# A change to a kernel

A Trainium2 kernel in Tile. Each change is traced through the code before it is run; then its result is given, and at the end why.

## The inputs

From the reference program:

~~~python
D_MODEL = 1024
BATCH = 1
SEQ = 512
DEPTH = 2
N_MIXERS = 3
MEM_LEN = 256
DA_HEADS = 8
DA_HEAD_DIM = 64
DA_QBLOCK = 128
ROPE_THETA = 10000.0
POOL_WINDOWS = (2, 4, 8, 16)
POOL_GROUPS = len(POOL_WINDOWS)
POOL_GROUP_DIM = D_MODEL // POOL_GROUPS
RET_HEADS = 4
RET_QK_DIM = D_MODEL // RET_HEADS
RET_V_DIM = 2 * RET_QK_DIM
RET_CHUNK = 128
XA_HEADS = 4
XA_HEAD_DIM = D_MODEL // XA_HEADS
D_FF = 2816
DEEPNORM_ALPHA = (2 * DEPTH) ** 0.25
DEEPNORM_BETA = (8 * DEPTH) ** -0.25
LN_EPS = 1e-5
N_DA = len(range(0, DEPTH, N_MIXERS))
N_POOL = len(range(1, DEPTH, N_MIXERS))
N_RET = len(range(2, DEPTH, N_MIXERS))
kernel_name = "hybrid_diffattn_pool_retention_deepnorm"
_drawn_inputs = setup_inputs
def setup_inputs(seed: int = 0) -> dict:
    key = jax.random.key(seed)
    ks = jax.random.split(key, 24)
    f32 = jnp.float32
    D, F = D_MODEL, D_FF
    nrm = lambda k, shape, std: jax.random.normal(k, shape, f32) * std
    x = nrm(ks[0], (BATCH, SEQ, D), 1.0)
    mem = nrm(ks[1], (BATCH, MEM_LEN, D), 1.0)
    offset = jax.random.randint(ks[2], (BATCH, 1), 0, 4096, dtype=jnp.int32)
    positions = (jnp.arange(SEQ, dtype=jnp.int32)[None, :] + offset).astype(jnp.int32)
    ffn_w_in = nrm(ks[3], (DEPTH, 2, D, 2 * F), D ** -0.5)
    ffn_w_out = nrm(ks[4], (DEPTH, 2, F, D), F ** -0.5 * DEEPNORM_BETA)
    ln_g = 1.0 + nrm(ks[5], (DEPTH, 4, D), 0.02)
    ln_b = nrm(ks[6], (DEPTH, 4, D), 0.02)
    da_w_qkv = nrm(ks[7], (N_DA, D, 3 * DA_HEADS * 2 * DA_HEAD_DIM), D ** -0.5)
    da_w_o = nrm(ks[8], (N_DA, DA_HEADS * 2 * DA_HEAD_DIM, D),
                 (DA_HEADS * 2 * DA_HEAD_DIM) ** -0.5 * DEEPNORM_BETA)
    da_lam_q = nrm(ks[9], (N_DA, 2, DA_HEAD_DIM), 0.1)
    da_lam_k = nrm(ks[10], (N_DA, 2, DA_HEAD_DIM), 0.1)
    da_subln_g = 1.0 + nrm(ks[11], (N_DA, 2 * DA_HEAD_DIM), 0.02)
    pool_w = nrm(ks[12], (N_POOL, POOL_GROUPS, POOL_GROUP_DIM, POOL_GROUP_DIM),
                 POOL_GROUP_DIM ** -0.5 * DEEPNORM_BETA)
    pool_b = nrm(ks[13], (N_POOL, POOL_GROUPS, POOL_GROUP_DIM), 0.02)
    pool_scale = 1.0 + nrm(ks[14], (N_POOL, D), 0.02)
    ret_w_qkvg = nrm(ks[15], (N_RET, D, 2 * RET_HEADS * RET_QK_DIM + 2 * RET_HEADS * RET_V_DIM),
                     D ** -0.5)
    ret_w_o = nrm(ks[16], (N_RET, RET_HEADS * RET_V_DIM, D),
                  (RET_HEADS * RET_V_DIM) ** -0.5 * DEEPNORM_BETA)
    xa_wq = nrm(ks[17], (DEPTH, D, D), D ** -0.5)
    xa_wkv = nrm(ks[18], (DEPTH, D, 2 * D), D ** -0.5)
    xa_wo = nrm(ks[19], (DEPTH, D, D), D ** -0.5 * DEEPNORM_BETA)
    return {"x": x, "mem": mem, "positions": positions,
            "ffn_w_in": ffn_w_in, "ffn_w_out": ffn_w_out, "ln_g": ln_g, "ln_b": ln_b,
            "da_w_qkv": da_w_qkv, "da_w_o": da_w_o, "da_lam_q": da_lam_q,
            "da_lam_k": da_lam_k, "da_subln_g": da_subln_g,
            "pool_w": pool_w, "pool_b": pool_b, "pool_scale": pool_scale,
            "ret_w_qkvg": ret_w_qkvg, "ret_w_o": ret_w_o,
            "xa_wq": xa_wq, "xa_wkv": xa_wkv, "xa_wo": xa_wo}
def setup_inputs(seed=0):
    import zlib
    import numpy as np
    out = dict(_drawn_inputs(seed))
    spreads = {}
    factors = {'da_lam_q': 8.0, 'da_subln_g': 23.537, 'pool_b': 4.029, 'pool_scale': 25.197}
    for name, (base, spread) in spreads.items():
        noise = np.random.default_rng([zlib.crc32(name.encode()), seed]).standard_normal(out[name].shape)
        drawn = base * np.exp(spread * noise) if base else spread * noise
        out[name] = __import__('jax').numpy.asarray(drawn.astype(out[name].dtype))
    for name, factor in factors.items():
        out[name] = (out[name] * factor).astype(out[name].dtype)
    return out
~~~

## The kernel

This version passes the check below. Parts that the changes do not touch are left out, as marked.

~~~python
import math
from contextlib import ExitStack, contextmanager, nullcontext
import numpy as np
import concourse.bass as bass
import concourse.tile as tile
from concourse import mybir
F32 = mybir.dt.float32
F32R = mybir.dt.float32r
I32 = mybir.dt.int32
AF = mybir.ActivationFunctionType
ALU = mybir.AluOpType
AX = mybir.AxisListType
PSUM = bass.MemoryType.PSUM
P = 128
D = 1024
S = 512
NT = S // P
KC = D // P
DFF = 2816
FC = DFF // P
DEPTH = 2
MEM = 256
ALPHA = (2 * DEPTH) ** 0.25
EPS = 1e-5
DA_H = 8
DA_DK = 64
XA_H = 4
WINDOWS = (2, 4, 8, 16)
LAM_INIT = 0.8 - 0.6 * math.exp(-0.3 * 0)
NEG = -float(2.0**100)
BAND = P + 16
LEAD, GAP = 6000, 900
MAIN = (
# ... lines 34 to 38 left out
W = dict(
# ... lines 40 to 43 left out
    last=1.0,
)
STEPS = (
# ... lines 47 to 49 left out
SC_ORDER = (0, 1, 2, 3)
HALVES = (slice(0, DA_DK), slice(DA_DK, P))
FFN_TURNS = (((0, 1, 2), ()), ((3, 4), (0, 1)), ((5, 6), (2, 3)), ((7, 8), (4, 5)), ((9, 10), (6, 7)))
FFN_LAST = (8, 9, 10)
GATES = {"xa": (0, 1)}
KEEP = 0
LAST = ((0, 0), (0, 1), (1, 0), (1, 1), (0, 2), (1, 2), (0, 3), (1, 3))
TURNS = ((1, 2), (0, 3))
APART, ROUND, LINE = {"ffn": 64, "da": 448, "pool": 64}, 512, 480
INV_FREQ_BITS = (
# ... lines 60 to 64 left out
def _two_pi_pieces():
    two_pi = 2.0 * math.pi
    pieces, rest = [], two_pi
    for bits in (11, 11, 11):
        e = math.floor(math.log2(abs(rest)))
        unit = 2.0 ** (e - bits + 1)
        c = math.floor(rest / unit) * unit
        pieces.append(c)
        rest -= c
    pieces.append(rest)
    return pieces
# ... lines 76 to 91 left out
WAIT = object()
def drain(units):
    for _ in units:
        pass
def few(units, n):
    for _ in range(n):
        next(units, None)
class Trunk:
    def __init__(self, tc, a, out, upto=8):
        self.tc, self.nc, self.a, self.out, self.upto = tc, tc.nc, a, out, upto
        self.side, self.late, self.gates = [], [], []
        self.ln_next_gb, self.kv_bufs = None, 8
        self.apart = APART["ffn"]
    def warm(self, tile, bank, n):
        for _ in range(n):
            self.nc.tensor.matmul(bank, tile[:, :P], tile[:, P:], start=True, stop=True)
    def split(self, hi, lo, src):
        return (
            self.nc.scalar.copy(hi, src),
            self.nc.vector.tensor_sub(lo, src, hi.bitcast(F32)),
        )
    def split_scaled(self, hi, lo, src, scale):
        self.nc.scalar.activation(hi, src, AF.Copy, scale=scale)
        self.nc.vector.scalar_tensor_tensor(
            lo, src, scale, hi.bitcast(F32), ALU.mult, ALU.subtract
        )
    def act(self, tag, shape=(P, S), dtype=F32R):
        return self.phase[tag].tile(list(shape), dtype, tag=tag, name=tag, bufs=self.bufs[tag])
    def pair(self, tag, shape=(P, S)):
        return self.act(tag, shape), self.act(tag, shape)
    def pool(self, name, **k):
        return self.tc.tile_pool(name=name, bufs=1, reuse_waits="tile", **k)
    def pad(self, ctx, nbytes):
        if nbytes:
            pool = ctx.enter_context(self.pool("pad"))
            pool.tile([P, nbytes // 4], F32, tag="pad", name="pad")
    def to_x(self, ctx):
        self.pad(ctx, ROUND - self.apart)
    def to_w(self, ctx):
        self.pad(ctx, self.apart)
    @contextmanager
    def phase_pool(self, gain, spare, **bufs):
        self.gain, self.spare, self.bufs, self.phase = gain, spare, bufs, {}
        with ExitStack() as ctx:
            for t in bufs:
                if t == "_x":
                    self.to_x(ctx)
                elif t == "_w":
                    self.to_w(ctx)
                else:
                    self.phase[t] = self.stage.get(t) or ctx.enter_context(self.pool(t))
            yield
    @contextmanager
    def stage_pools(self, w, raw, order):
        with ExitStack() as ctx:
            self.stage = {}
            for n in order:
                if n == "wh" == order[0]:
                    self.to_w(ctx)
                if n == "mem":
                    self.to_x(ctx)
                self.stage[n] = ctx.enter_context(self.pool(n))
            self.banks = {n: ctx.enter_context(self.pool(n, space=PSUM)) for n in ("px", "py", "yz")}
            self.w_bufs, self.raw_bufs, self.aux_turn = w, raw, 0
            self.raw_rows = 2 if raw == dict(raw=4) else 4
            yield
    def raw_tile(self, shape, tag="raw"):
        return self.stage[tag].tile([P] + list(shape), F32, tag=tag, name=tag, bufs=self.raw_bufs[tag])
    def mm(self, name):
        return self.mmp.tile([P, S], F32, tag="mm", name=name)
    def aux(self, name, tag=None):
        if tag is None:
            tag = list(self.banks)[self.aux_turn % 3]
            self.aux_turn += 1
        return self.banks[tag].tile([P, S], F32, tag=tag, name=name, bufs=2)
    def small(self, tag, shape=(P, 2)):
        return self.smallp.tile(list(shape), F32, tag=tag, name=tag)
    def tmp(self, tag, shape=(P, S)):
        return self.act(tag, shape, F32)
    def mm3(self, out, w, x, start, stop, again=False):
        mm = self.nc.tensor.matmul
        self.first_mm = mm(out, w[0], x[0], start=start, stop=False, skip_group_check=again)
        mm(out, w[0], x[1], start=False, stop=False, skip_group_check=again)
        self.last_mm = mm(out, w[1], x[0], start=False, stop=stop, skip_group_check=again)
        return 3 * max(107, out.shape[-1] * 0.42)
    def weave(self, main, side, gap, lead=0):
        self.clock, credit, weight = 0, -lead, 1.0
        for ns in main:
            ns = ns or 0
            self.clock += ns
            credit += ns
            while credit >= gap * weight:
                credit -= gap * weight
                weight = next(side, WAIT)
                if weight is WAIT:
                    credit, weight = 0, 1.0
                weight = weight or 1.0
        self.clock = float("inf")
        drain(side)
    def raw(self, shape, src):
        t = self.raw_tile(shape)
        self.nc.sync.dma_start(t, src)
        return t
    def raw_cols(self, w, c0, width=256):
        raw = self.raw_tile((8, 256))
        self.last_load = self.nc.sync.dma_start(
            raw[:, :, :width], w[:, c0 : c0 + width].rearrange("(k p) n -> p k n", p=P)
        )
        return raw
    def split_weights(self, hi, lo, src):
        if not self.gates:
            return self.split(hi, lo, src)
        gate = self.gates.pop(0)
        act, dve = self.turned if gate == NT and not self.late else self.ends[min(gate, NT - 1)]
        with self.tc.issue_after(act.ins):
            self.nc.scalar.copy(hi, src)
        with self.tc.issue_after(dve.ins):
            low = self.nc.vector.tensor_sub(lo, src, hi.bitcast(F32))
        if gate == 1:
            self.queue_behind(self.passes[2], low)
    def hl(self, shape, down=False):
        if "dl" in self.bufs:
            self.slot += 1
            if down or self.by_fours and self.slot % 4 == 0:
                n, near, far = 2 * S, self.apart // 4, (ROUND - self.apart) // 4
                views = []
                for tag, extra, at in (("dh", near, 0 if down else near), ("dl", far, far if down else 0)):
                    t = self.act(tag, (P, n + extra))[:, at : at + n]
                    views.append(t.rearrange("p (a b) -> p a b", a=shape[1]))
                return tuple(views)
        return (
            self.stage["wh"].tile(shape, F32R, tag="wh", name="wh", bufs=self.w_bufs),
            self.stage["wl"].tile(shape, F32R, tag="wl", name="wl", bufs=self.w_bufs),
        )
    def cols(self, raw, j):
        w = self.hl([P, 8, P])
        self.split_weights(w[0], w[1], raw[:, :, j * P : (j + 1) * P])
        return w
    def cols_rope(self, c0, wait=False):
        nc = self.nc
        w = self.hl([P, 8, P])
        raw = self.raw_block(self.a["da_w_qkv"][0][:, c0 : c0 + P].rearrange("(k p) n -> p k n", p=P))
        src = raw.rearrange("p a b -> p (a b)").rearrange("p (c h q e) -> p c q h e", h=2, q=2, e=16)
        hi, lo = (t.rearrange("p k (m q h e) -> p (k m) q h e", m=2, q=2, h=2) for t in w)
        nc.scalar.copy(hi, src)
        with self.tc.issue_after(self.turned[1].ins) if wait else nullcontext():
            for q in range(2):
                self.last_low = nc.vector.tensor_sub(
                    lo[:, :, q], src[:, :, q], hi[:, :, q].bitcast(F32)
                )
        return w
    def wide(self, raw):
        got = []
        for j in range(0, 8, 4):
            t = self.hl([P, 4, 256])
            self.split_weights(t[0], t[1], raw[:, j : j + 4])
            got += [(t[0][:, i], t[1][:, i]) for i in range(4)]
        return got
    def rows(self, w, k0, kn, c0, homes=None):
        got = []
        for k in range(0, kn, self.raw_rows):
# ... lines 253 to 264 left out
            for j in range(0, n, 2):
                t = self.hl([P, 2, S])
                self.split_weights(t[0], t[1], raw[:, j : j + 2])
                got += [(t[0][:, i], t[1][:, i]) for i in range(2)]
        return got
    def xs(self, k, t0=0, t1=S):
        h, j = divmod(k, 4)
        return self.xh[h][:, j, t0:t1], self.xl[h][:, j, t0:t1]
    def project(self, out, w, parts=((0, S),)):
        for t0, t1 in parts:
            for k in range(KC):
                yield self.mm3(
                    out[:, t0:t1],
                    (w[0][:, k], w[1][:, k]),
                    self.xs(k, t0, t1),
                    start=k == 0,
                    stop=k == KC - 1,
                )
    def load_gains(self, layer, i):
        got = [self.tmp(tag, (P, D)) for tag in self.gain]
        for t, n in zip(got, ("ln_g", "ln_b")):
            self.nc.sync.dma_start(t, self.a[n][layer, i][None].to_broadcast([P, D]))
        return got
    def begin_ln(self, layer, i, scale):
# ... lines 289 to 294 left out
        self.ln_sums = [
            self.smallp.tile([P, 2], F32, tag=f"sums{t}", name="sums", bufs=1) for t in range(NT)
        ]
        self.last_ln = layer * 4 + i + 1 == self.upto
        self.make_xt = not self.last_ln and self.ln_next != "pool"
        if self.make_xt:
            self.new_xt()
    def ln_add(self, t, half, scale, ps):
        X = self.X[t][:, half * S : (half + 1) * S]
        self.nc.vector.scalar_tensor_tensor(
            X, X, scale, ps, ALU.mult, ALU.add, accum_out=self.ln_sums[t][:, half : half + 1]
        )
    def ln_token(self, t):
# ... lines 308 to 317 left out
        y = [X[:, c] for c in cols]
        sq = self.act(self.spare, (P, D), mybir.dt.bfloat16)
        square = nc.scalar.activation(sq, X, AF.Square, bias=mean, accum_out=var)
        nc.scalar.activation(var, var, AF.Copy, scale=1.0 / D, bias=EPS * self.ln_scale**2)
# ... lines 322 to 335 left out
    def last_summed(self, c0, ps):
# ... lines 337 to 368 left out
        nc.vector.tensor_tensor(e["m0"], e["m0"], e["mean"], ALU.subtract)
        last = nc.vector.scalar_tensor_tensor(e["c"], e["d"], e["m0"], e["c"], ALU.mult, ALU.add)
        with self.tc.issue_after(last.ins):
            for y, c in zip(self.end_y, halves):
                nc.vector.scalar_tensor_tensor(y, X[:, c], e["mean"], g[:, c], ALU.add, ALU.mult)
# ... lines 374 to 378 left out
    def summed(self, half, t, scale, ps):
        self.ln_add(t, half, scale, ps)
        if self.late and (half, t) in TURNS:
            self.turn_late(len(self.late) - 1)
        if half:
            self.ln_token(t)
    def turn_late(self, wait=0):
        while self.late[wait:]:
            t = self.late.pop(0)
            for half in range(2):
                self.turn(t, half)
    def new_xt(self):
        self.xh = [self.xtp.tile([P, 4, S], F32R, tag="xh", name="xh") for _ in range(2)]
        self.xl = [self.xtp.tile([P, 4, S], F32R, tag="xl", name="xl") for _ in range(2)]
        self.factors = self.factor_views()
    def turn(self, t, half, tag="px"):
        bank = tag if "ra" in self.stage else self.turn_banks and self.turn_banks[half]
        pt = self.aux("pt", bank).rearrange("p (c n) -> p c n", c=4)
        c0 = half * S
# ... lines 398 to 407 left out
    def queue_behind(self, ins, first):
        info = mybir.DependencyInfo(mybir.DependencyClass.NoSync, mybir.DependencyReason.DATA)
        self.tc.add_manual_dep(ins.ins, first.ins.name, info, reason="queue_behind")
    def behind(self):
        return self.tc.issue_after(self.last_mm.ins)
    @contextmanager
    def after(self, group):
        with ExitStack() as ctx:
            for i in group:
                ctx.enter_context(self.tc.issue_after(i.ins))
            yield
    def transpose4(self, pt, blocks):
        self.turns = [self.nc.tensor.transpose(pt[:, j], b, self.ident) for j, b in enumerate(blocks)]
        self.last_turn = self.turns[-1]
    def to_tokens(self, parts, w, k0, kn, first, last, scale, homes=(None, None), ready=None):
        nc = self.nc
        ws, order = [None, None], LAST if last else sorted(LAST)
        self.sum_begins, self.sum_ends = [], []
        early = order[:3] if ready else ()
        def weights(half):
            if ws[half] is None:
                ws[half] = self.rows(w, k0, kn, half * S, homes[half])
        def some(ps, half, t, ks):
            o = slice(t * P, (t + 1) * P)
            for k in ks:
                h = parts[k]
                ns = self.mm3(
                    ps, (h[0][:, o], h[1][:, o]), ws[half][k], k == 0, k == kn - 1, bool(early)
                )
                if k == 0:
                    self.sum_begins.append(self.first_mm)
                yield ns
# ... lines 440 to 445 left out
            for turn in out_turns:
                self.queue_behind(turn, self.last_mm)
            yield from some(sums[2], *early[2], (ready - 1,))
        for n, (half, t) in enumerate(order):
            c = slice(half * S, (half + 1) * S)
            weights(half)
            if n < len(early):
                ps = sums[n]
                yield from some(ps, half, t, range(ready, kn))
            else:
                ps = self.mm("ps")
                yield from some(ps, half, t, range(kn))
            self.sum_ends.append(self.last_mm)
            if last:
                self.summed(half, t, scale if first else 1.0, ps)
            else:
                X = self.X[t][:, c]
                nc.vector.scalar_tensor_tensor(
                    X, X, scale if first else 1.0, ps, ALU.mult, ALU.add
                )
                yield None
    def ffn(self, layer, j, ln, beside=()):
        w_in, w_out = self.a["ffn_w_in"][layer, j], self.a["ffn_w_out"][layer, j]
        self.seven_of, self.factors = {}, self.factor_tiles()
        self.slot, self.by_fours = 0, True
        nc, n, beside = self.nc, len(FFN_TURNS), iter(beside)
        at_start = bool(self.load_rest)
        downs = {i: self.down(d, w_out, 2.0 * ALPHA if i == 1 else 1.0) for i, (_, d) in enumerate(FFN_TURNS) if d}
        def start(turn):
            ups = FFN_TURNS[turn][0]
            early = (2, 1, 1) if turn == 0 else (0, 0)
            rest = self.load_rest.pop if turn == 0 and at_start else lambda: lambda: None
            got = [self.up(w_in, u, lane, early[lane], rest() if lane == 0 else None) for lane, u in enumerate(ups)]
            for lane, g in enumerate(got):
                next(g)
                if lane == 1:
                    rest()()
            if turn > 1:
                next(downs[turn])
            return got + [downs[i] for i in downs if i == turn]
        works = start(0)
        if at_start:
            zeros = self.act("hb", (P, P + S), mybir.dt.bfloat16)
            nc.vector.memset(zeros, 0.0)
            idle = self.aux("idle", "yz")
            self.warm(zeros, idle, 7)
            for tag, half in (("px", 0), ("py", 1)):
                for t in self.late[:2]:
                    self.turn(t, half, tag)
# ... lines 495 to 506 left out
        next(works[0])
        act, dve = self.first_split
        if self.begins:
            for late, first in zip(self.begins, (act, dve)):
                self.queue_behind(late, first)
        second = self.second_factors()
# ... lines 513 to 520 left out
        for turn in range(n):
            behind, self.by_fours = turn == n - 1, turn == 0
            for step in range(1 if turn == 0 else 0, 9 if behind else 7):
                if turn == 0 and (step == 3 or step == 2 and at_start):
                    next(second)
                if step == 4:
# ... lines 527 to 535 left out
                if behind and step > 3:
                    few(beside, 2)
                for lane, w in enumerate(works[: None if not behind or step > 1 else -1]):
                    if not (at_start and turn == 0 and lane < 2 and step == 1):
                        next(w, None)
                    if turn == 0 and lane == 1 and step == 2 and at_start:
                        next(works[0])
                    if turn == 0 and lane == 0 and step == 2 and not at_start:
                        next(second)
                    if at_start and turn == 0 and lane == 0 and step == 3:
# ... lines 546 to 550 left out
    def factor_views(self):
        views = [t.rearrange("p a (b n) -> p (a b) n", n=2 * P) for t in self.xh + self.xl]
        got = [v[:, i : i + 4] for v in views for i in (0, 4)]
        return list(zip(got[:4], got[4:]))
    def factor_tiles(self):
        new = lambda: [self.act("xe", (P, 4, 2 * P)) for _ in range(3)]
        return self.factor_views() + list(zip(new(), new()))
    def second_factors(self):
        nc, F, H = self.nc, self.factors, 2 * P
        s1, a21, a11, a12 = (self.tmp("hb", (P, 4, H)) for i in range(4))
        s2 = self.tmp("sr", (P, 4, H))
        def sums():
            for r, (hi, lo) in zip((a11, a12), F):
                nc.vector.tensor_tensor(r, hi.bitcast(F32), lo.bitcast(F32), ALU.add)
# ... lines 565 to 567 left out
        def part(i, x, o=slice(0, H)):
            return self.split(F[i][0][:, :, o], F[i][1][:, :, o], x)
# ... lines 570 to 599 left out
    def up(self, w, u, lane, early, between):
        nc, H = self.nc, 2 * P
        def source(row, col):
            c0 = (col - 1) * DFF + u * H
            return w[(row - 1) * S : row * S, c0 : c0 + H].rearrange("(k p) n -> p k n", p=P)
        def load(tag, *block):
            t = self.raw_tile((4, H), tag)
            self.last_load = nc.sync.dma_start(t, source(*block))
            return t
        def more(t, *block):
            nc.gpsimd.dma_start(t, source(*block), accum_op=ALU.add)
        def operand(raw, *behind):
            v = self.hl([P, 4, H])
            with self.after([act for act, _ in behind]):
                hi = nc.scalar.copy(v[0], raw)
            with self.after([dve for _, dve in behind]):
                lo = nc.vector.tensor_sub(v[1], raw, v[0].bitcast(F32))
            splits.append((hi, lo))
            return v
        def product(ps, v, a, start=False, passes=False):
            if passes or between and start and a == 0:
                by_passes(ps, v, a)
                return
            x = self.factors[a]
            for j in range(2):
                o = slice(j * P, (j + 1) * P)
                for k in range(4):
                    self.mm3(
                        ps[:, j], (v[0][:, k, o], v[1][:, k, o]), (x[0][:, k], x[1][:, k]),
                        start and j == k == 0, j == 1 and k == 3, True,
                    )
        def by_passes(ps, v, a, which=range(3)):
            x = self.factors[a]
            halves = [(n, i, l) for n in range(8) for i, l in ((0, 0), (0, 1))]
            for group in ([halves[:8], halves[8:], [(n, 1, 0) for n in range(8)]][w] for w in which):
                for n, i, l in group:
                    j, k = divmod(n, 4)
                    self.last_mm = nc.tensor.matmul(
                        ps[:, j], v[i][:, k, j * P : (j + 1) * P], x[l][:, k],
                        start=n == i == l == 0, stop=n == 7 and i == 1, skip_group_check=True,
                    )
# ... lines 641 to 644 left out
        sp = lambda: self.tmp("ha" if third else "sp", (P, 2, H))
        yz = "py" if third else "yz"
        ra = load("ra", 1, 1)
        if between:
            between()
        rc = load("rc", 2, 1)
# ... lines 651 to 683 left out
        hr = self.tmp("hr", (P, 2, S))
# ... lines 685 to 734 left out
        elif third:
            self.waiting = u, hr
        else:
            self.seven_of[u] = self.seven(hr)
        yield
    def seven(self, hr):
        nc, H = self.nc, 2 * P
        a11, a12, a21, a22 = hr[:, 0, :H], hr[:, 1, :H], hr[:, 0, H:], hr[:, 1, H:]
        ha, hb = self.pair("ha", (P, 2, H)), self.pair("hb", (P, 5, H))
        self.split(ha[0], ha[1], hr[:, :, :H])
        sr = self.tmp("sr", (P, 4, H))
        s1, s2, s3, s4 = (sr[:, i] for i in range(4))
        nc.vector.tensor_tensor(s1, a22, a21, ALU.subtract)
        nc.vector.scalar_tensor_tensor(s2, s1, -1.0, a11, ALU.mult, ALU.subtract)
        nc.vector.scalar_tensor_tensor(s4, s2, -1.0, a12, ALU.mult, ALU.subtract)
        nc.vector.tensor_tensor(s3, a11, a21, ALU.subtract)
        self.split(hb[0][:, 1:], hb[1][:, 1:], sr)
        self.split(hb[0][:, 0], hb[1][:, 0], a22)
        return [tuple(t[:, i] for t in h) for h, m in ((ha, 2), (hb, 5)) for i in range(m)]
    def down(self, pairs, w, scale):
        nc = self.nc
        r0 = pairs[0] * 2 * P
        rows = w[r0 : r0 + 4 * P].rearrange("(k c p) n -> p c k n", c=2, p=P)
        def load(i, c, half):
            t = self.tmp(f"b{i}", (P, 2, S))
            nc.sync.dma_start(t, rows[:, c - 1, :, (half - 1) * S : half * S])
            return t
# ... lines 762 to 764 left out
        def operand(raw):
            t = self.hl([P, 2, S], True)
            self.split(t[0], t[1], raw)
            return [(t[0][:, i], t[1][:, i]) for i in range(2)]
        def more(t, x):
            nc.vector.tensor_tensor(t, t, x, ALU.add)
        def product(ps, b, a, ws, start=False):
            o = slice(b * P, (b + 1) * P)
            for c, e in ((0, 2 * P), (2 * P, S)):
                for k in range(2):
                    h, l = hs[k][a]
                    self.mm3(
                        ps[:, c:e], (h[:, o], l[:, o]), [w[:, c:e] for w in ws[k]],
                        start and c == k == 0, k == 1 and e == S, True,
                    )
        started = set()
        def add(ps, t, half):
            X = self.X[t][:, half * S : (half + 1) * S]
            by = 1.0 if (t, half) in started else scale
            started.add((t, half))
            op = ALU.subtract if half else ALU.add
            nc.vector.scalar_tensor_tensor(X, X, by, ps, ALU.mult, op)
        B = range(2)
# ... lines 788 to 790 left out
        for b in B:
            xs.append(self.aux("px", "px"))
            product(xs[b], b, 0, ws, True)
            add(xs[b], b, 0)
        yield
        ws = operand(b21)
        for b in B:
            ps = self.aux("py", "py")
            product(ps, b, 1, ws, True)
            add(ps, b, 0)
        yield
# ... lines 802 to 805 left out
        for b in B:
            zs.append(self.aux("pz", "py"))
            product(zs[b], b, 3, ws, True)
            add(zs[b], 2 + b, 1)
        yield
# ... lines 811 to 819 left out
            add(xs[b], b, 1)
        yield
        ws = operand(b12)
        for b in B:
            product(xs[b], b, 5, ws)
            add(xs[b], 2 + b, 1)
        yield
        ws = operand(b11)
        for b in B:
            product(xs[b], b, 2, ws)
            add(xs[b], 2 + b, 0)
        yield
    def plain_down(self, w, layer, j, ln, beside):
        tiles = [[self.raw_tile((2, S), t) for t in ("ra", "ra", "rc")]]
        tiles.append([self.tmp(t, (P, 2, S)) for t in ("b4", "b3", "b2")])
        for half in range(2):
            for t, u in zip(tiles[half], FFN_LAST):
                src = w[u * 2 * P : (u + 1) * 2 * P, half * S : (half + 1) * S]
                self.nc.sync.dma_start(t, src.rearrange("(c p) n -> p c n", p=P))
        yield
        ws = [[], []]
        def operand(half, k):
            t = tiles[half][k]
            if half == 0:
                v = self.hl([P, 2, S])
            elif k < 2:
                v = self.pair("hb", (P, 2, S))
            else:
                v = [[self.act("ha") for c in range(2)] for _ in range(2)]
                for c in range(2):
                    self.split(v[0][c], v[1][c], t[:, c])
                ws[half].append(v)
                return
            self.second = self.split(v[0], v[1], t)[1]
            ws[half].append([[x[:, c] for c in range(2)] for x in v])
        def product(ps, half, t, k, n=slice(0, S)):
            o = slice(t * P, (t + 1) * P)
            for c in range(2):
                h = [x[:, c, o] for x in self.seven_of[FFN_LAST[k]]]
                self.mm3(ps, h, [x[c][:, n] for x in ws[half][k]], k == c == 0, k == 2 and c == 1)
        operand(0, 0)
        yield
        sums = []
        for n, (half, t) in enumerate(LAST):
            if n == 2:
                if (layer, j) == (1, 0):
                    self.pool_bands()
                self.begin_ln(layer, ln, 2.0)
                for k in (1, 2):
# ... lines 869 to 903 left out
    def rope_tables(self):
        nc = self.nc
        r, Sn = self.ropeC, self.ropeS
        t = self.act("hr", (P, 2, S), I32)
        pi32, ang, k, kh = t[:, 0], t[:, 1].bitcast(F32), t[:, 0].bitcast(F32), Sn
        nc.sync.dma_start(pi32, self.a["positions"].to_broadcast([P, S]))
        yield
        V = nc.vector
# ... lines 912 to 915 left out
        M = float(1.5 * 2**23)
        def rounded(dst, src, by):
            V.tensor_scalar(dst, src, float(np.float32(by)), M, ALU.mult, ALU.add)
            yield
            V.tensor_scalar(dst, dst, M, None, ALU.subtract)
            yield
        def less(m, c):
            V.scalar_tensor_tensor(r, m, -c, r, ALU.mult, ALU.add)
# ... lines 924 to 951 left out
    def lam(self):
# ... lines 953 to 958 left out
        d = self.ropep.tile([P, 2], F32, name="lam_d")
        nc.vector.tensor_reduce(d, lq, AX.X, ALU.add)
        nc.scalar.activation(d, d, AF.Exp)
        n = self.ropep.tile([P, 1], F32, name="nlam")
# ... lines 963 to 965 left out
    def raw_block(self, src):
        raw = self.raw_tile((4, 256))
        home = raw.rearrange("p a b -> p (a b)").rearrange("p (k n) -> p k n", k=src.shape[1])
        self.nc.sync.dma_start(home, src)
        return raw
    def da_value_weights(self, h):
        c = 2 * D + h * P
        w = self.a["da_w_qkv"][0][:, c : c + 256].rearrange("(k p) n -> p k n", p=P)
        ws = []
        for j in range(0, KC, 4):
            t = self.hl([P, 4, 256])
            self.split_weights(t[0], t[1], self.raw_block(w[:, j : j + 4]))
            ws += [(t[0][:, i], t[1][:, i]) for i in range(4)]
        return ws
    def da_values(self, ws, t, vs):
        ps = self.mm("v").rearrange("p (t n) -> p t n", t=2)
        for i in range(2):
            o = (t + i) * P
            for k in range(KC):
                yield self.mm3(ps[:, i], self.xs(k, o, o + P), ws[k], k == 0, k == KC - 1)
        self.turn_late()
        v = self.act("v", (P, 2, 2, 2, P))
        ps = ps.rearrange("p t (h n) -> p t h n", h=2)
        self.split(v[:, :, :, 0], v[:, :, :, 1], ps)
        vs += [v[:, i] for i in range(2)]
    def da_rope(self, ps):
        nc = self.nc
        t1, t2 = self.tmp("rt"), self.tmp("rt")
        nc.vector.stream_shuffle(t2, ps, [(i + 16) % 32 for i in range(32)])
        nc.vector.tensor_tensor(t1, ps, self.ropeC, ALU.mult)
        nc.gpsimd.tensor_tensor(t2, t2, self.ropeS, ALU.mult)
        nc.vector.tensor_tensor(t1, t1, t2, ALU.add)
        return t1
    def da_query(self, ps):
        q = self.pair("qk")
        self.split_scaled(q[0], q[1], self.da_rope(ps), DA_DK**-0.5)
        return q
    def da_key(self, ps):
        k = self.pair("qk")
        self.split(k[0], k[1], self.da_rope(ps))
        return k
# ... lines 1007 to 1039 left out
    def da_mix(self, st, i):
        nc = self.nc
        p, sm, rc, cf = st.pop(("m", i))
        with self.tc.issue_after(st["masked"].ins):
            nc.vector.reciprocal(rc, sm[:, 1:2])
            nc.vector.scalar_tensor_tensor(cf, sm[:, 0:1], self.nlam, rc, ALU.mult, ALU.mult)
            nc.vector.scalar_tensor_tensor(p[0], p[1], cf, p[0], ALU.mult, ALU.add)
        st["p", i] = p[0]
    def da_turn(self, st, i):
        pt = self.aux("pt").rearrange("p (c n) -> p c n", c=NT)
        p = st.pop(("p", i))
        self.transpose4(pt, [p[:, j * P : (j + 1) * P] for j in range(i + 1)])
        a = self.pair("a", (P, NT, P))
        with self.tc.high_priority():
            self.split(a[0][:, : i + 1], a[1][:, : i + 1], pt[:, : i + 1])
        st["a", i] = a
# ... lines 1056 to 1085 left out
    def da_scale(self, st):
        o, f = st["o"], st["f"]
        for i in range(NT):
            if st["h"] == DA_H - 1 and i % 2:
                self.nc.vector.tensor_scalar(o[:, i], o[:, i], f[:, i : i + 1], None, ALU.mult)
            else:
                self.nc.scalar.activation(o[:, i], o[:, i], AF.Copy, scale=f[:, i : i + 1])
    def da_turn_out(self, st):
        pt, o = self.aux("pt"), st.pop("o")
        self.transpose4(pt.rearrange("p (c n) -> p c n", c=NT), [o[:, i] for i in range(NT)])
        hi, lo = self.pair("oT")
        self.split_scaled(hi, lo, pt, self.subg)
        return hi, lo
# ... lines 1099 to 1151 left out
    def diff_attention(self, layer, ln):
        self.mask = self.act("mask", (P, S), mybir.dt.bfloat16)
        self.nc.gpsimd.memset(self.mask[:, : S - P], 0.0)
        self.nc.gpsimd.tensor_copy(self.mask[:, S - P :], self.maskr)
        self.heads, self.oT = [], [None] * DA_H
        self.weave(self.da_main(), self.da_side(), GAP)
        self.begin_ln(layer, ln, 1.0)
        home = lambda tag: lambda: self.pair(tag)
        values = lambda: [t[:, i] for t in [self.act("v", (P, 2, S))] for i in range(2)]
        homes = [[home("qk")] * 4, [home("low"), home("low"), values, values]]
        self.turn_banks = "px", "py"
        drain(self.to_tokens(self.oT[4:], self.a["da_w_o"][0], 4, 4, False, True, ALPHA, homes, 3))
    def pool_bands(self):
        nc, L = self.nc, self.layerp
        braw = self.tmp("hb", (P, 4, 2, BAND))
        nc.sync.dma_start(braw, self.a["band"])
        self.bandh, self.bandf = (L.tile([P, 4, BAND], F32R, name=n) for n in ("bandh", "bandf"))
        self.bandl = L.tile([P, 4, 16], F32R, name="bandl")
        nc.scalar.copy(self.bandh, braw[:, :, 0])
        nc.scalar.copy(self.bandf, braw[:, :, 1])
        nc.vector.tensor_sub(
            self.bandl, braw[:, :, 1, :16], self.bandf[:, :, :16].bitcast(F32)
        )
    def pool_loads(self):
        nc = self.nc
        w = self.a["pool_w"][0].rearrange("g k n -> (g k) n")
        self.pool_w = self.tmp("pw", (P, KC, 256))
        nc.sync.dma_start(self.pool_w, w.rearrange("(k p) n -> p k n", p=P))
    def pool_bias(self):
        nc = self.nc
        rows, self.pool_rows = self.a["pool_b"].rearrange("l g c -> l (g c)"), []
        for half in range(2):
            c = slice(half * S, (half + 1) * S)
            sc, bs = self.tmp("p"), self.tmp("p")
            nc.sync.dma_start(sc, self.a["pool_scale"][:, c].to_broadcast([P, S]))
            nc.sync.dma_start(bs, rows[:, c].to_broadcast([P, S]))
            nc.scalar.mul(bs, bs, 1.0 / ALPHA)
            nc.gpsimd.tensor_tensor(bs, bs, sc, ALU.mult)
            self.pool_rows.append((sc, bs))
    def pool_weights(self):
        nc = self.nc
        for half, (sc, bs) in enumerate(self.pool_rows):
            for g in range(2):
                r = self.pool_w[:, 4 * half + 2 * g : 4 * half + 2 * g + 2]
                f = sc[:, None, g * 256 : (g + 1) * 256].to_broadcast([P, 2, 256])
                nc.vector.tensor_tensor(r, r, f, ALU.mult)
        for t in range(NT):
            for half, (sc, bs) in enumerate(self.pool_rows):
                x = self.X[t][:, half * S : (half + 1) * S]
                nc.gpsimd.dma_start(x, bs, accum_op=ALU.add)
# ... lines 1202 to 1259 left out
    def keep_memory(self):
        self.kept = {}
        for c, pair in self.mem_tiles.items():
            self.kept[c] = []
            for t, n in zip(pair, "hl"):
                home = self.dramp.tile([P, 2 * MEM], F32, name=f"kept{c}{n}")
                self.nc.sync.dma_start(home, t.rearrange("p c n -> p (c n)").bitcast(F32))
                self.kept[c].append(home)
    def kept_memory(self):
        self.mem_order, self.memT = tuple(range(KC)), []
        for c in range(0, KC, 2):
            pair = []
            for n, home in zip("hl", self.kept[c]):
                t = self.stage["mem"].tile([P, 2, MEM], F32R, name=f"mem{c}{n}")
                self.nc.sync.dma_start(t.rearrange("p c n -> p (c n)").bitcast(F32), home)
                pair.append(t)
            self.memT += [(pair[0][:, i], pair[1][:, i]) for i in range(2)]
    def load_memory(self, tag):
# ... lines 1278 to 1285 left out
        mem = lambda c, n: home(c).tile([P, 2, MEM], F32R, name=f"mem{c}{n}")
# ... lines 1287 to 1304 left out
        if LINE < 480:
            self.stage["mem"].tile([P, (480 - LINE) // 4], F32, name="mempad")
    def xa_kv(self, w, h):
        kt = self.keys.pop(0) if self.keys else (yield from self.xa_k(w, h))
        return kt, (yield from self.xa_v(w, h))
    def xa_k(self, w, h, raw=None, then=None, turn=True):
        rk = raw or self.raw_cols(w, h * 256)
        ps = self.mm("pk").rearrange("p (c n) -> p c n", c=2)
# ... lines 1313 to 1327 left out
    def kv_tiles(self, shape):
        return tuple(
            self.kvp.tile(list(shape), F32R, tag="kv", name="kv", bufs=self.kv_bufs) for _ in range(2)
        )
# ... lines 1332 to 1388 left out
    def early_kv(self, layer, ln, heads, raws):
        w, keys = self.a["xa_wkv"][layer], {}
        def load_more():
            keys[1] = self.raw_cols(w, 256)
            with self.tc.issue_after(self.last_load.ins):
                self.pool_loads()
            raws.append(self.raw_cols(w, D + 256))
            with self.tc.issue_after(self.last_load.ins):
                self.ln_next_gb = self.load_gains(layer, ln)
        for h in range(heads):
            kt = yield from self.xa_k(w, h, keys.get(h, raws[0]), load_more if h == 0 else None)
            self.kv.append((kt, (yield from self.xa_v(w, h, raws[1 + h]))))
        self.keys.append((yield from self.xa_k(w, heads, turn=False)))
    def xa_main(self, layer):
        wq, wkv = self.a["xa_wq"][layer], self.a["xa_wkv"][layer]
        early = len(self.kv)
        for h in range(XA_H):
# ... lines 1406 to 1427 left out
            if 0 < early and h + early < XA_H:
                self.kv.append((yield from self.xa_kv(wkv, h + early)))
        yield from self.to_tokens(self.oT, self.a["xa_wo"][layer], 0, 4, True, False, ALPHA)
    def xa_side(self):
        for h in range(XA_H):
            while h >= len(self.heads) or self.clock < self.heads[h][0] + 3000:
                yield WAIT
            yield from self.xa_head(*self.heads[h][1])
    def cross_attention(self, layer, ln):
        bufs = dict(q=8, _w=0, oT=10, gb=2) if layer == 0 else dict(q=8, oT=10, gb=2)
        if layer == 0:
            self.kv, self.keys = [], []
            late, mem = self.side_pool("mem"), self.side_pool("mem")
            with self.other_pools():
                self.stage["mem"], self.stage["late"] = mem, late
                with self.phase_pool(("gb", "gb"), "p", pT=6, p=4, kv=8, _x=0, **bufs):
                    self.kvp = self.phase["kv"]
                    with self.tc.high_priority():
# ... lines 1446 to 1450 left out
        else:
            with self.later, self.phase_pool(("gb", "gb"), "p", pT=6, p=4, _x=0, **bufs):
                self.xa(layer, ln)
    def xa(self, layer, ln):
        self.heads, self.oT = [], []
        self.weave(self.xa_main(layer), self.xa_side(), 2500)
        self.begin_ln(layer, ln, 1.0)
        kv = lambda: self.kv_tiles((P, S))
        homes = [[lambda: self.pair("q")] * 4, [kv] * 4]
        drain(self.to_tokens(self.oT[4:], self.a["xa_wo"][layer], 4, 4, False, True, ALPHA, homes))
    def run(self):
        tc, nc, a = self.tc, self.nc, self.a
        with ExitStack() as ctx:
            pool = lambda name, bufs, **k: ctx.enter_context(tc.tile_pool(name=name, bufs=bufs, **k))
# ... lines 1465 to 1471 left out
            c = lambda shape, name, dt=F32: self.constp.tile(shape, dt, name=name)
            self.X = [self.tokp.tile([P, D], F32, name=f"X{t}") for t in range(NT)]
            def load_x(t, c=slice(0, D)):
                return nc.sync.dma_start(self.X[t][:, c], a["x"][0, t * P : (t + 1) * P, c])
            self.ident = c([P, P], "ident")
            nc.sync.dma_start(self.ident, a["ident"])
            load_half = lambda half: [load_x(t, slice(half * S, (half + 1) * S)) for t in range(2)]
            first = load_half(0)
            def second_half():
                info = mybir.DependencyInfo(mybir.DependencyClass.Sync, mybir.DependencyReason.DATA)
                self.tc.add_manual_dep(load_half(1)[0].ins, first[0].ins.name, info, reason="second_half")
            self.load_rest = [lambda: (load_x(2), load_x(3)), second_half]
            self.mhalf = c([P, NT], "mhalf")
            nc.gpsimd.memset(self.mhalf, -0.5)
            self.new_xt()
            self.last_mm = self.begins = self.turn_banks = None
            self.late, self.ln_next = list(range(NT)), "ffn"
            stages = (self.ffn_first, self.mixer, self.cross_attention, self.ffn_second)
            for i in range(self.upto):
                layer, ln = divmod(i, 4)
                stages[ln](layer, ln)
    def side_pool(self, name):
        self.side.append(self.pool(name, side="right"))
        return self.side[-1].__enter__()
    def close_side(self):
        self.side.pop().__exit__(None, None, None)
    def ffn_pools(self):
        self.apart = APART["ffn"]
        return self.stage_pools(3, dict(ra=4, rc=3), ("wh", "wl", "ra", "rc"))
    def other_pools(self, order=("wh", "wl", "raw"), raw=2):
        return self.stage_pools(5, dict(raw=raw), order)
    def ffn_phase(self, **more):
        bufs = dict(b1=1, b3=1, b2=1, b4=1, dl=1, xe=6, dh=1, hb=4, sp=4, ha=4, sr=1, hr=3)
        return self.phase_pool(("hr", "sr"), "sp", **bufs, **more)
    def ffn_first(self, layer, ln):
        with self.ffn_pools():
            if layer == 0:
                self.ropep = self.side_pool("rope")
                with self.ffn_phase():
                    self.ffn(layer, 0, ln, self.da_constants())
            else:
                self.layerp = self.side_pool("pool")
                with self.ffn_phase():
                    self.ffn(layer, 0, ln)
    def ffn_second(self, layer, ln):
        with self.ffn_pools(), self.ffn_phase():
            self.ffn(layer, 1, ln)
    def mixer(self, layer, ln):
        self.apart = APART["pool" if layer else "da"]
        if layer == 0:
            bufs = dict(low=4, rt=2, a=4, o=2, qk=8, _x=0, v=4, _w=0, oT=11, mask=1, p=8)
            with self.other_pools(raw=4), self.phase_pool(("v", "v"), "rt", **bufs):
                self.diff_attention(layer, ln)
            self.close_side()
        else:
            self.later = ExitStack()
            self.later.enter_context(self.stage_pools(4, dict(raw=2), ("wh", "wl", "mem", "p", "raw")))
            self.to_w(self.later)
            self.kvp = self.later.enter_context(self.pool("kv"))
            bufs = dict(p=4, pw=1, gb=2, _x=0, pooled=16, sq=1)
            with self.phase_pool(("gb", "gb"), "sq", **bufs):
                side = self.pool_mixer(layer, ln)
                with self.tc.high_priority():
# ... lines 1535 to 1542 left out
    def da_constants(self):
        nc, a = self.nc, self.a
        c = lambda shape, name, dt=F32: self.ropep.tile(shape, dt, name=name)
# ... lines 1546 to 1558 left out
_INS = [
# ... lines 1560 to 1563 left out
def kernel(**inputs):
    import concourse.bacc as _bacc
    from concourse.bass_utils import run_bass_kernel_spmd as _run
    nc = _bacc.Bacc("TRN2", target_bir_lowering=False, num_devices=1)
    given = {n: np.asarray(inputs[n]) for n in _INS}
    given.update(shape_constants())
    arrays, aps = {}, {}
    for name, a in given.items():
        a = np.ascontiguousarray(a)
        arrays[f"in_{name}_dram"] = a
        aps[name] = nc.dram_tensor(
            f"in_{name}_dram", a.shape, mybir.dt.from_np(a.dtype), kind="ExternalInput"
        ).ap()
    out = nc.dram_tensor("out_0_dram", (1, S, D), F32, kind="ExternalOutput").ap()
# ... lines 1578 to 1582 left out
~~~

## The check

Each version is built for the chip and then run in the instruction-level simulator with its race detector on. The run must end, and the outputs must be finite and agree with the reference within bounds. A version can fail by a data race, a semaphore race, a deadlock, NaN or inf, wrong values, a read of memory that it has not written, or a refusal by the build. The simulator fills memory that was never written with NaN and refuses most reads of bytes that still belong to an earlier tile. Tile gives a tile its slot at its first write; tiles of one tag take their slots in the order in which the code first writes them, while other ready work may be reordered; a deadlock over slots is found when the kernel is built. The race detector takes semaphore waits and drains, with what follows from them, as order. Queue order serves between TensorE's matmuls and transposes, except in the row-tile case below; on another engine it does not order a compute instruction's write after an earlier compute instruction's read, whatever the distance. It also counts as data races, when nothing orders them, two engines on one PSUM bank and 32-partition quadrant, reads included; two matmuls from different row tiles of one tiling mode into one bank and quadrant; and two Pool instructions in which different Q7 cores both read or both write the same 16 partitions, the cores being counted from each operand's start partition. A wait on an engine's compute instruction covers its earlier compute instructions. Most reads of SBUF or PSUM bytes last written under another tensor's name are refused, padding included.

## Change 1, to the kernel above

~~~diff
--- before.py
+++ after.py
@@ -210,15 +210,17 @@
         if gate == 1:
             self.queue_behind(self.passes[2], low)
     def hl(self, shape, down=False):
-        if "dl" in self.bufs:
-            self.slot += 1
-            if down or self.by_fours and self.slot % 4 == 0:
+        if "below" in self.bufs:
+            self.slot += down or self.by_fours
+            if down or self.by_fours and self.slot % 4 > 1:
                 n, near, far = 2 * S, self.apart // 4, (ROUND - self.apart) // 4
-                views = []
-                for tag, extra, at in (("dh", near, 0 if down else near), ("dl", far, far if down else 0)):
-                    t = self.act(tag, (P, n + extra))[:, at : at + n]
-                    views.append(t.rearrange("p (a b) -> p a b", a=shape[1]))
-                return tuple(views)
+                if self.slot % 2:
+                    t, at = self.act("below", (P, 2 * n + near)), 0 if down else near
+                else:
+                    t, at = self.act("above", (P, 2 * n + far)), far if down else 0
+                return tuple(
+                    t[:, at + i : at + i + n].rearrange("p (a b) -> p a b", a=shape[1]) for i in (0, n)
+                )
         return (
             self.stage["wh"].tile(shape, F32R, tag="wh", name="wh", bufs=self.w_bufs),
             self.stage["wl"].tile(shape, F32R, tag="wl", name="wl", bufs=self.w_bufs),
@@ -1497,11 +1499,11 @@
         self.side.pop().__exit__(None, None, None)
     def ffn_pools(self):
         self.apart = APART["ffn"]
-        return self.stage_pools(3, dict(ra=4, rc=3), ("wh", "wl", "ra", "rc"))
+        return self.stage_pools(2, dict(ra=4, rc=3), ("wh", "wl", "ra", "rc"))
     def other_pools(self, order=("wh", "wl", "raw"), raw=2):
         return self.stage_pools(5, dict(raw=raw), order)
     def ffn_phase(self, **more):
-        bufs = dict(b1=1, b3=1, b2=1, b4=1, dl=1, xe=6, dh=1, hb=4, sp=4, ha=4, sr=1, hr=3)
+        bufs = dict(b1=1, b3=1, b2=1, b4=1, above=1, xe=6, below=1, hb=4, sp=4, ha=4, sr=1, hr=3)
         return self.phase_pool(("hr", "sr"), "sp", **bufs, **more)
     def ffn_first(self, layer, ln):
         with self.ffn_pools():
~~~

### Trace

**Step 1. The diff, hunk by hunk.**
- `hl`: the test key moves from `"dl"` to `"below"`. `self.slot` now grows by `down or self.by_fours` instead of by 1 on every call. The diverted up operands are those with `slot % 4 > 1`, instead of `slot % 4 == 0`. A diverted pair now lies whole in one tile, tag `below` for an odd slot and `above` for an even one, where it used to be split over `dh` and `dl`.
- `ffn_pools`: the first argument of `stage_pools` goes 3 → 2, so `w_bufs` for tags `wh` and `wl` is 2 in every ffn.
- `ffn_phase`: `dl=1` becomes `above=1` and `dh=1` becomes `below=1`, in the same places.
- PSUM banks and semaphores are not named by any changed line.

**Step 2. Are the new views in bounds?** `n = 1024`, `near = 64 // 4 = 16`, `far = 448 // 4 = 112` floats. `below` is 2064 floats. An up operand takes 16..1040 and 1040..2064, and a down operand 0..1024 and 1024..2048. `above` is 2160 floats. An up operand takes 0..2048, and a down operand 112..1136 and 1136..2160. The last one ends exactly at the tile's end. The two halves of a pair never overlap. `rearrange` gives [P,4,256] for ups and [P,2,512] for downs, as the callers index them. Closed by `t[:, at + i : at + i + n]`.

**Step 3. Space.** Old `dh` + `dl` is 4160 + 4544 = 8704 bytes. New `below` + `above` is 8256 + 8640 = 16896, which is 8192 more. One `wh` and one `wl` buffer of 4096 bytes each go away, which is 8192 less. The net is zero bytes per partition.

**Step 4. Are operands and types legal?** The pair is still F32R in SBUF, written by ScalarE `copy` and VectorE `tensor_sub` and read by TensorE. Every view starts at a multiple of 4 bytes, the element alignment the Trainium skill's SBUF page asks for. The padding floats are read by nobody. Both halves are written by `operand` before any product reads them, under the new tile's own name.

**Step 5. Does the slot arithmetic run as meant in turn 0?** `self.slot = 0` and `by_fours = True` at the start. Calls 1, 2, 3, 4, 5, 6, 7 give wh, above, below, wh, wh, above, below. Four live pairs remain possible, as before (3 + 1), and call k reuses the home of call k − 4. `down or self.by_fours` adds a bool, which Python accepts. The schedule of turn 0 has the same depth in pairs as before.

**Step 6. The downs.** With `by_fours` False only `down=True` calls count, so seven operands per `down` alternate between `below` and `above`. Each step's products use `ws` from that step's `operand`, as in `ws = operand(b21)` followed by both `product(xs/ps, b, ...)`. The pair from two operands back has its last reader in an earlier step. Some operands of `down` are left out. Those printed need only one live pair, and two exist. No cycle shows here.

**Step 7. Who still takes `wh`/`wl` after turn 0?** Ups of turns 1 to 4, through `v = self.hl([P, 4, H])` with `down` False, and `plain_down`. How long the ups hold each `v` lies in left-out lines of `up`, so nothing is claimed for them.

**Step 8. How many pairs does `plain_down` hold at once?** In `operand(half, k)`, `if half == 0: v = self.hl([P, 2, S])` is followed by `ws[half].append(...)`. `down` is not passed. `self.by_fours = turn == 0` is False in the last turn, where the work on `FFN_LAST` belongs. Thus k = 0, 1, 2 of half 0 each take one `wh` and one `wl` tile: `operand(0, 0)` first, then those in `for k in (1, 2):` at n == 2 (its body is partly left out). `tiles[0]` has three entries and `product` closes its group at `k == 2 and c == 1`, so all three k are needed for half 0. That makes three pairs, where the changed pools have two.

**Step 9. Might pair 0 be free before pair 2 is written?** `product` reads `ws[half][k]` for each token tile t. Half 0 appears in `LAST` at n = 0, 1, 4 and 6, that is (0,0), (0,1), (0,2) and (0,3). Every one of these sums reads pair 0, with `k == c == 0` as its start. So the release of pair 0 waits for the k = 0 matmuls of (0,3), the seventh sum. The write of pair 2 (`self.split(v[0], v[1], t)`) needs the slot of pair 0 when `w_bufs` is 2: the writes of one tag take slots in code order, pair 0 in one slot, pair 1 in the other, pair 2 in whichever comes free. Pair 1 is just as long-lived, as (0,3) reads it too.

**Step 10. Could (0,3)'s k = 0 and k = 1 matmuls run ahead of pair 2?** They would have to be placed while (0,0), (0,1) and (0,2) are still open, each lacking its k = 2 product. The sums' PSUM allocation is left out. The printed PSUM tags are `px`, `py`, `yz` with 2 banks each, plus `mm`, within 8 banks. With all sums in one tag of two buffers, (0,0) or (0,1) must be evacuated before (0,2) or (0,3) gets a bank, and neither can finish without pair 2. Even spread over the tags, six earlier sums stand before (0,3) in code order, and half-0 sums cannot finish. A reordering that rescues this would need banks for all four half-0 sums at once. The chain therefore is: write of pair 2 → release of pair 0 or 1 → matmuls of (0,3) → a bank from an unfinished half-0 sum → pair 2. With `w_bufs` at 3 the chain never began, because pair 2 had its own slot.

**Step 11. Does anything divert one of the three?** `hl` diverts only under `down or self.by_fours and ...`, and both are False here. `above` and `below` stand unused by `plain_down`. Half 1 uses `hb` and `ha`, not these tags. No line relieves the shortage.

**Step 12. Other places.** `other_pools` and the pool mixer keep 5 and 4 buffers, and their `bufs` contain no `below`, so `hl` there takes the ordinary path. No reference to `dh` or `dl` is left in the printed lines.

**Step 13. Weighing.** Views, bytes and the down rotation hold. The certain shortage is three simultaneously live `wh`/`wl` pairs against two slots in `plain_down`, which the first ffn already reaches. Tile tracks releases, so this should appear as a slot cycle at build and not as corrupt data. The residual doubt is the left-out order and banks of the sums. The forecast is a deadlock.

Verdict before the run: it deadlocks (chance of passing: 6 in 100).

### Result

The version deadlocked.

~~~text
DeadlockException: Deadlock detected!
Tile wh_3795 (needed by I-3797, InstTensorCopy from kernel.py::110) is waiting for a slot of tag 'wh' (without tag= or offset=, a tile's tag is its name) of pool 'wh' (bufs=2); all of that tag's slots are held by wh_3597, wh_3791.
Tile ps_3982 (needed by I-3983, InstMatmult from kernel.py::173) is waiting for a slot of tag 'yz' of pool 'yz' (bufs=2); all of that tag's slots are held by ps_3703, ps_3913.
If the tiles on a line above must be live at the same time, raise bufs= for their tag or give some of them another tag.
  line 1580, in kernel: with tile.TileContext(nc) as tc:
~~~

## Trying a fix

Step 8 found this: `plain_down` needs three pairs against `bufs=2`. In the message wh_3597 and wh_3791 hold tag `wh`, and wh_3795 waits. The second line, ps_3982 behind ps_3703 and ps_3913 on `yz`, matches step 10. Pair 2 needs another home.

~~~diff
--- before.py
+++ after.py
@@ -844,5 +844,5 @@
             t = tiles[half][k]
             if half == 0:
-                v = self.hl([P, 2, S])
+                v = self.hl([P, 2, S], k == 2)
             elif k < 2:
                 v = self.pair("hb", (P, 2, S))
~~~

Pairs 0 and 1 fill the two `wh`/`wl` slots, and pair 2 goes to `below` or `above`, whichever was used two operands back. The printed readers of that home are products of `down`, which need nothing from `plain_down`. Space stays the same and both down views are in bounds. The risk is an order edge in left-out lines, for example on `self.second`, or another shortage that this deadlock hid. That risk looks moderate. Chance of passing: 77 in 100.

The patched version passed the check.

The run confirms that sending pair 2 to `below` or `above` ends the deadlock; the patched version was not run on a chip. It cures the shortage, with no order edge added. `wh` and `wl` stay at two buffers. Pair 2 now shares homes with the operands of `down`. The left-out order edges that the forecast feared did not deadlock. No other printed place shows the slip.

## Why change 1 failed

The rule is in the message: a tile waits while all slots of its tag are held by tiles still live. Tile frees a slot only after its tile's last access, here a read, and each half-0 sum reads every pair. Before the change the 3 passed to `stage_pools` protected these lines, one slot for each entry of `tiles[0]`. Outside turn 0 the new homes open only to calls that pass a true `down`.

On a chip. The build stops while the instructions are being ordered, so no program exists and nothing reaches a chip.

The trace in hindsight. Steps 8 and 9 decided it, and both hold: three pairs, read by the sums at n = 0, 1, 4 and 6, against two slots. Step 11 holds as well: nothing diverted a pair. Step 8 rested partly on left-out lines for the calls with k = 1 and 2, and step 10 on the unseen allocation of the sums. The message settles that a sum waits on `yz`, not which sums hold its banks. It does not show step 13's claim that the first ffn already reaches the shortage. Step 7's doubt about how long the ups hold their operands is settled for this build by the patched version, which keeps two `wh`/`wl` buffers and passes.

To carry over. When a change lowers a tag's `bufs`, even where it moves the lost capacity to other tags, list every caller that still takes the old tag, here `plain_down` as well as the ups, and count how many of its tiles are live before the first can be released.
